# A change to a kernel

A Trainium2 kernel in raw Bass. Each change is traced through the code before it is run; then its result is given, and at the end why.

## The inputs

From the reference program:

~~~python
D_MODEL = 1024
BATCH = 1
SEQ = 1024
DEPTH = 1
DEC_BATCH = 8
DEC_SEQ = 4
PAST_LEN = 512
PAGE_SIZE = 128
HEAD_DIM = 64
MIX_W = D_MODEL
RW_W = MIX_W // 2
ATT_W = MIX_W - RW_W
RW_HEADS = RW_W // HEAD_DIM
ATT_HEADS = ATT_W // HEAD_DIM
IDX_HEADS = 4
IDX_DIM = 64
MAX_TOPK = 256
Q_BLOCK = 128
W_LORA = 64
A_LORA = 64
G_LORA = 128
GN_EPS = 64e-5
LN_EPS = 1e-5
D_FF = 11 * D_MODEL // 4
CONV_W = 3
NUM_BUCKETS = 32
MAX_DISTANCE = 128
DEEPNORM_ALPHA = (2 * DEPTH) ** 0.25
DEEPNORM_BETA = (8 * DEPTH) ** -0.25
SHIFT_COLS = 3 * RW_W + W_LORA + A_LORA + G_LORA
ATT_COLS = 3 * ATT_W + IDX_HEADS * IDX_DIM + IDX_DIM + IDX_HEADS
IN_COLS = SHIFT_COLS + ATT_COLS
kernel_name = 'rwkv7_dsa_hybrid_step'
~~~

The reference program's inputs, by name, type and shape:

~~~text
x_prompt: float32 [1, 1024, 1024]
x_sample: float32 [8, 4, 1024]
cache_k: float32 [1, 40, 128, 8, 64]
cache_v: float32 [1, 40, 128, 8, 64]
cache_kidx: float32 [1, 40, 128, 64]
page_table: int32 [8, 4]
state_wkv: float32 [1, 8, 8, 64, 64]
state_shift: float32 [1, 8, 1, 1792]
state_conv: float32 [1, 8, 2, 2816]
rel_bias: float32 [32, 8]
w_in: float32 [1, 1024, 3652]
shift_mu: float32 [1, 1792]
rw_w0: float32 [1, 512]
rw_w_up: float32 [1, 64, 512]
rw_a0: float32 [1, 512]
rw_a_up: float32 [1, 64, 512]
rw_g_up: float32 [1, 128, 512]
rw_k_k: float32 [1, 512]
rw_k_a: float32 [1, 512]
rw_r_k: float32 [1, 8, 64]
rw_gn_g: float32 [1, 512]
rw_gn_b: float32 [1, 512]
w_out: float32 [1, 1024, 1024]
ln1_g: float32 [1, 1024]
ln1_b: float32 [1, 1024]
ffn_w_up: float32 [1, 1024, 5632]
ffn_conv_w: float32 [1, 3, 2816]
ffn_conv_b: float32 [1, 2816]
ffn_w_down: float32 [1, 2816, 1024]
ln2_g: float32 [1, 1024]
ln2_b: float32 [1, 1024]
~~~

## The kernel

This version passes the check below. Parts that the changes do not touch are left out, as marked.

~~~python
import math
from contextlib import ExitStack
import numpy as np
import concourse.bass as bass
from concourse import mybir
F32 = mybir.dt.float32
F16 = mybir.dt.float16
I32 = mybir.dt.int32
U32 = mybir.dt.uint32
ALU = mybir.AluOpType
ACT = mybir.ActivationFunctionType
AX = mybir.AxisListType
# ... lines 13 to 21 left out
HP = H // 2
# ... lines 23 to 40 left out
C = 64
DC = math.exp(-0.5)
# ... lines 43 to 60 left out
class Banks:
    def __init__(self):
        self.names, self.by, self.nth = {}, [], []
    def add(self, name, by):
        assert name not in self.names
        self.names[name] = len(self.by)
        self.nth.append(self.by.count(by) + 1)
        self.by.append(by)
    def number(self, name):
        return self.names[name]
UNITS = [(j, hp) for j in range(TQ) for hp in range(HP)]
def blocks4(j):
    return [list(range(b, min(b + 4, j + 1))) for b in range(0, j + 1, 4)]
def pt_by(j, h, q):
    return "dve" if h % 2 == 1 and q == len(blocks4(j)) - 1 else "act"
SAMPLE_STEPS = {3: ("slogits", 0), 4: ("sexp", 0), 10: ("slogits", 1), 11: ("sexp", 1),
                14: ("sprobs", 0), 16: ("svalues", 0), 17: ("sheads", 0),
                18: ("sprobs", 1), 20: ("svalues", 1), 21: ("sheads", 1)}
# ... lines 79 to 85 stand in the diff
PAGES_AHEAD = 14
BIAS_BY = ("dve", "act")
BIAS_STEPS = {4: ("sbias", 0), 6: ("sbias", 1)}
def att_order():
    n = len(UNITS)
    steps = [("lg", 0), ("ex", 0)]
    for u in range(n + 1):
        if u + 1 < n:
            steps.append(("lg", u + 1))
        if u in SAMPLE_STEPS:
            steps.append(SAMPLE_STEPS[u])
        if u >= 1:
            steps.append(("av", u - 1))
        if u < n:
            steps.append(("pt", u))
        if u >= 1:
            steps.append(("mx", u - 1))
        if u + 1 < n:
            steps.append(("ex", u + 1))
        for step in FIRST_ITEM.get(u, ()):
            steps.append(("rw", step))
    return steps
WI_STEP = (0, 1)
def plan_banks():
# ... lines 110 to 116 left out
    def token_rows(slab, by, first=1, ahead=None):
        for t in range(first if ahead is None else ahead):
            b.add(("row", slab, t), by)
        b.add(("part", slab), by)
        for t in (first, TQ, *range(first + 1, TQ)):
# ... lines 122 to 143 left out
    for kind, u in att_order():
# ... lines 145 to 164 left out
def sample_banks(b, kind, g):
    if kind == "slogits":
        for k in (1, 0):
            b.add(("slg", g, k), "dve")
    if kind == "sprobs":
        for k in range(2):
            b.add(("spt", g, k), "act")
    if kind == "svalues":
        b.add(("sav", g), "act")
    if kind == "sheads":
        b.add(("sat", g), "act")
# ... lines 176 to 192 stand in the diff
        items = {"p": k, "a": k - 1, "b": k - 2, "c": k - 3, "d": k - 4}
        for kind, who, *x in RW_PERIOD:
            if who == "z0":
                if k == 1:
                    steps.append((kind, 0))
                continue
            if who == "s":
# ... lines 200 to 210 stand in the diff
    "am": (("am", 0, "act"), ("am", 1, "act")), "wz": (("wz", 0, "act"), ("wz", 1, "act")),
# ... lines 212 to 218 stand in the diff
    "zload": tuple(("zload", c, "act") for c in range(HP)), "zout": tuple(("zout", c, "act") for c in range(HP)),
    "zst": tuple(("zst", c, "dve") for c in range(HP)), "zcen": (("zcen", "act"),), "zvar": (("zvar", "act"),)}
def rw_step_banks(b, kind, i, *x):
    for name, *y, by in RW_BANKS.get(kind, ()):
        b.add((name, i, *y), by)
    if kind == "ch":
        b.add(("ch", i, *x), "dve")
    if kind == "tl":
        b.add(("tl", i, *x), "act")
    if kind == "sm":
        for h in range(2):
            b.add(("sm", i, *x, h), "dve")
    if kind == "lp":
# ... lines 232 to 234 left out
    if kind == "lx":
# ... lines 236 to 240 left out
def ln1_order():
    steps = []
    for t in range(TQ + 1 + 2):
        if t == TQ - 2:
            steps.append(("part", t))
        if t <= TQ:
            steps.append(("row", t))
        if t >= 2:
            steps.append(("t1", t - 2))
        if t == TQ:
            steps += [("up", (0, 0)), ("up", (1, 0))]
        if t == TQ + 1:
            steps += [("up", (0, 1)), ("up", (1, 1))]
    return steps
# ... lines 255 to 272 left out
    for kind, t in ln1_order():
# ... lines 274 to 333 left out
for _name, _a in CONSTS.items():
# ... lines 335 to 337 left out
def rconstants():
    r = np.arange(P)
    f = np.float32
    j, t = r[:, None] % C, np.arange(C)[None, :]
    before, upto = j < t, j <= t
# ... lines 343 to 348 left out
    c["cen"] = (np.eye(P) - (r[:, None] // D == r[None, :] // D) / D).astype(f)
# ... lines 350 to 358 left out
for _name, _a in RCONSTS.items():
    RCONST_AT[_name] = (N_RCONST, _a.shape[1])
    N_RCONST += _a.shape[1]
def step_kernel(nc, i, o):
    ctx = ExitStack()
    with ctx:
# ... lines 365 to 484 left out
        filled = sem("filled")
# ... lines 486 to 525 left out
        def out_dma(eng, dst, src):
            outs[0] += 1
            return eng.dma_start(dst, src).then_inc(outs_done, 16)
        pages_in = [sem(f"pages_in{q}") for q in range(4)]
        wkv_out, wkvs_out, rconsts_in, rawl_in, raw_in, zr_in, s_in, lowrank_in, mx_ready = (sem(n) for n in (
            "wkv_out", "wkvs_out", "rconsts_in", "rawl_in", "raw_in", "zr_in", "s_in", "lowrank_in", "mx_ready"))
        derived_ready, state_placed, lor_scaled, lor_shifted, lor_ready = (sem(n) for n in (
            "derived_ready", "state_placed", "lor_scaled", "lor_shifted", "lor_ready"))
        scaled, shifted, gates_ready, sq_ready, ll_ready, exp_ready, rk_ready, norm_ready, p_done = (sem(n) for n in (
            "scaled", "shifted", "gates_ready", "sq_ready", "ll_ready", "exp_ready", "rk_ready", "norm_ready", "p_done"))
        lor_tanh = sem("lor_tanh")
# ... lines 537 to 545 stand in the diff
        def bcl(a, n):
            return a.unsqueeze(2).broadcast_to([a.shape[0], a.shape[1], n])
        def sample_attention_tensor(pe, mm, kind, g):
            def logits(g):
                b = open_bank(pe, ("slg", g, 1))
                mm(b[:, 0:NS], REP[0:NS, P * g:P * g + P], SIX[0:NS, PAST:LS], True, False)
                mm(b[:, 0:NS], HIREP[0:H * NT, :], SBIAS[0:H * NT, PAST:LS], False, False)
                for hp in range(HP):
                    for q in range(4):
                        last = mm(b[32 * q:32 * q + 32, 0:NS], QBD[:, 4 * g + q, hp, :], KTT[:, hp, T:TOK], False, hp == HP - 1)
                last.then_inc(filled, 1)
# ... lines 557 to 602 left out
        def sample_attention_scalar(act, kind, g):
            if kind == "sexp":
                act.wait_ge(snm_ready, g + 1)
                act.activation(SP[:, g, :], SP[:, g, :], ACT.Exp, bias=SST[:, g, 2:3],
# ... lines 607 to 676 left out
        LL, E2, TM, TM2, KK = (region(HT) for _ in range(5))
# ... lines 678 to 680 left out
        EX = region(8, C + 1)
# ... lines 682 to 689 left out
        NORM = [(YS, SQ, YC, RSTD, FO)] * (NI - 1) + [tuple(words(XT0 + HT * n, HT) for n in range(5))]
# ... lines 691 to 694 left out
        Y0 = region(4, 2, C)
# ... lines 696 to 700 left out
        SM = [words(a, 8, 4, C) for a in SETS]
        TL = [words(a + 2048, 4, 3, P) for a in SETS]
        AM = [words(a + 3584, 8, C) for a in SETS]
        AL = [[words(a + 4096 + 512 * n, 8, C) for n in range(2)] for a in SETS]
        WZ = [words(a + 4096, 8, P) for a in SETS]
        TI = [words(a + 5120, 4, 2, C) for a in SETS]
        XI = [words(a + 5632, 8, C) for a in SETS]
        PP = [words(a + 6144, 2, 4, C) for a in SETS]
# ... lines 709 to 727 left out
        ZLL, ZE2, ZE3, ZN, ZKK, ZKM = (region(HP, NS) for _ in range(6))
# ... lines 729 to 734 left out
        MSM, ML, M0T, EYE2 = rcon("msm"), rcon("ml", 5, C), rcon("m0t"), rcon("eye2")
        CEN, ZMSK, ZAM, EYE32, BSEL = (rcon(n) for n in ("cen", "zmsk", "zam", "eye32", "bsel"))
# ... lines 737 to 765 left out
        def rw_sync(sp, load_slab):
# ... lines 767 to 776 left out
            for n in range(2, NI):
                sp.wait_ge(shifted, 3 * n)
                rw_raw_dma(sp, n)
                if n == 2:
                    emptied(sp, ("zout", 0, HP - 1))
# ... lines 782 to 788 left out
                if n >= 5 and n % 2 == 1:
                    c = (n - 5) // 2
                    emptied(sp, ("ch", 2 * c + 1, 7))
                    sp.dma_start(o["wkv_p"][c], ST[:, 2 * TQ, :]).then_inc(wkv_out, 16)
            sp.wait_ge(p_done, NI)
            emptied(sp, ("bo", NI - 1))
            sp.wait_ge(filled, plan.number(("am", NI - 1, 1)) + 1)
            load_slab(SL_OUT)
            load_slab(SL_OUT + 1)
            for c in range(2, HP):
                emptied(sp, ("ch", 2 * c + 1, 7))
                sp.dma_start(o["wkv_p"][c], ST[:, 2 * TQ, :]).then_inc(wkv_out, 16)
        def rw_tensor(pe, mm, out_halves):
            low = {"zw": (BOTH[0], 0, WAUP), "za": (BOTH[1], 0, WAUP), "zg": (slice(0, P), 1, GUP)}
# ... lines 803 to 806 left out
            def gate(i):
# ... lines 808 to 815 left out
            def ss(i):
# ... lines 817 to 819 left out
                channel_sums("ss", i, ONES2, TM)
            def bo(i):
                pe.wait_ge(rk_ready, i + 1)
                channel_sums("bo", i, ONES2, TM)
            def tl(i, blk):
                if blk == 0:
                    pe.wait_ge(p_done, i + 1)
                b = open_bank(pe, ("tl", i, blk))
# ... lines 828 to 830 left out
            def score_products(i, bp):
                bs = [open_bank(pe, ("sm", i, bp, h)) for h in range(2)]
                for k in range(2):
                    for m in range(2):
                        t = slice(P * (2 * bp + k) + C * m, P * (2 * bp + k) + C * m + C)
                        for a, c0 in ((BE, 0), (GA, 2 * C)):
                            for h in range(2):
                                last = mm(bs[h][BOTH[m], 4 * C * k + c0:4 * C * k + c0 + 2 * C], a[BOTH[h], t],
                                          kr_pair(i)[BOTH[h], :, t], True, True)
                                if (k, m, c0) == (1, 1, 2 * C):
                                    last.then_inc(filled, 1)
            def am(i):
                bs = [open_bank(pe, ("am", i, h)) for h in range(2)]
                for k in range(4):
                    for m in range(2):
                        t = slice(P * k + C * m, P * k + C * m + C)
                        for h in range(2):
                            last = mm(bs[h][BOTH[m], C * k:C * k + C], KRB[BOTH[h], 0, t], BE[BOTH[h], t], True, True)
# ... lines 849 to 851 left out
            def bv(i):
                sm, tlq = SM[i % 2], TL[i % 2]
                if i == 0:
                    pe.wait_ge(rconsts_in, 16)
                emptied(pe, ("tl", i, 3))
                emptied(pe, ("sm", i, 1, 1))
                b = open_bank(pe, ("bv", i))
                for n, (k, h) in enumerate(units):
                    for s in BOTH:
                        last = mm(b[s, D * n:D * n + D], sm[s, n, 2, :], tlq[s, k, 0, D * h:D * h + D], True, True)
                last.then_inc(filled, 1)
            def level_products(i, l):
# ... lines 864 to 870 left out
                for w in range(4):
                    for e in range(2):
                        for m in range(2):
                            last = mm(bs[m][BOTH[e], C * w:C * w + C], al[BOTH[m], 2 * w + e, :], x[BOTH[m], 2 * w + e, :], True, True)
# ... lines 875 to 880 left out
            def level_update(i, l):
# ... lines 882 to 885 left out
                for w in range(4):
                    for m in range(2):
                        for e in range(2):
                            last = mm(bs[e][BOTH[m], C * w:C * w + C], ti[BOTH[e], w, m, :], pp[BOTH[e], m, w, :], True, True)
                            if (w, m) == (3, 1):
                                last.then_inc(filled, 1)
            def wz(i):
                x, kb = XI[i % 2], KB[i % 2]
                emptied(pe, ("bv", i))
# ... lines 895 to 901 left out
            def gh(i):
# ... lines 903 to 924 left out
            def ry(i):
                w, t, sm = WZ[i % 2], TL[i % 2], SM[i % 2]
                bs = [open_bank(pe, ("r", i, m)) for m in range(2)]
                for k in range(4):
                    for h in range(2):
                        for m in range(2):
                            last = mm(bs[m][BOTH[h], C * k:C * k + C], w[BOTH[m], 4 * h + k, 0:D], sm[BOTH[m], 4 * h + k, 1, :],
# ... lines 932 to 935 left out
                for k in range(4):
                    for h in range(2):
                        for m in range(2):
                            mm(bs[m][BOTH[h], C * k:C * k + C], t[BOTH[m], k, 0, D * h:D * h + D], sm[BOTH[m], 4 * h + k, 3, :],
                               True, False)
                    for h in range(2):
                        for m in range(2):
                            last = mm(bs[m][BOTH[h], C * k:C * k + C], w[BOTH[m], 4 * h + k, D:P], sm[BOTH[m], 4 * h + k, 1, :],
# ... lines 944 to 946 left out
            def ch(i, n):
# ... lines 948 to 951 left out
                else:
                    emptied(pe, ("ch", i, n - 1) if n else ("ch", i - 1, 7))
                b = open_bank(pe, ("ch", i, n))
# ... lines 955 to 957 left out
            def y(i):
                emptied(pe, ("r", i, 1))
                emptied(pe, ("ch", i, 6))
                b = open_bank(pe, ("y", i))
                for n in range(8):
                    for s in BOTH:
                        last = mm(b[s, C * n:C * n + C], ST[s, 8 * (i % 2) + n, :], RT3[s, n // 2, C * (n % 2):C * (n % 2) + C],
                                  True, True)
                last.then_inc(filled, 1)
            def cen(i):
                emptied(pe, ("y", i))
                channel_sums("cen", i, CEN, NORM[i][0])
            def var(i):
                emptied(pe, ("cen", i))
                channel_sums("var", i, ONES2, NORM[i][1])
            def zg(i):
                low_rank(i, "zg")
# ... lines 975 to 977 left out
            heads = [(e, h4) for e in range(2) for h4 in range(4)]
            pair_of = lambda e, h4: 2 * e + h4 // 2
            def zgate(_):
                pe.wait_ge(gup_in, 16)
                for name in ("zw", "za", "zg"):
                    s, q, up = low[name]
                    b = open_bank(pe, ("z" + name, 0))
                    for c in range(HP):
                        last = mm(b[:, NS * c:NS * c + NS], up[s, P * c:P * c + P], sampled(LOR[s, q, :]), True, True)
                    last.then_inc(filled, 1)
# ... lines 988 to 994 stand in the diff
                pe.wait_ge(zp_done, 1)
                b = open_bank(pe, ("ztl", 0))
                for n, a in enumerate((ZKR[:, :, 0, :], ZX[:, 8:12, :], ZBE, ZGA)):
                    for e, h4 in heads:
                        s = BOTH[h4 % 2]
                        last = mm(b[rows_of(h4), 4 * D * e + D * n:4 * D * e + D * n + D], a[s, pair_of(e, h4), :], IDN[s, s], True, True)
                last.then_inc(filled, 1)
            def zsm(_):
                b = open_bank(pe, ("zsm", 0))
                for n, a in enumerate((ZBE, ZGA)):
# ... lines 1005 to 1014 left out
            def za2(_):
                emptied(pe, ("ztl", 0))
                emptied(pe, ("zam", 0))
                b = open_bank(pe, ("za2", 0))
# ... lines 1019 to 1027 left out
            def zx(_):
                emptied(pe, ("zbv", 0))
                pe.wait_ge(zin_ready, 1)
                b = open_bank(pe, ("zx", 0))
# ... lines 1032 to 1035 left out
            def zwt(_):
                emptied(pe, ("zx", 0))
                bs = [open_bank(pe, ("zwt", 0, q)) for q in range(2)]
# ... lines 1039 to 1048 left out
            def zload(_):
                pe.wait_ge(s_in, 16 * 4 * HP)
                for c in range(HP):
                    b = open_bank(pe, ("zload", 0, c))
# ... lines 1053 to 1055 left out
            def zout(_):
                pe.wait_ge(zs_done, 1)
                for c in range(HP):
                    b = open_bank(pe, ("zout", 0, c))
# ... lines 1060 to 1062 left out
            def zws(_):
                emptied(pe, ("zload", 0, HP - 1))
                emptied(pe, ("zwt", 0, 1))
                for e in range(2):
                    b = open_bank(pe, ("zws", 0, e))
# ... lines 1068 to 1071 left out
            def zy(_):
# ... lines 1073 to 1079 left out
                pe.wait_ge(zu_ready, 2)
# ... lines 1081 to 1092 left out
            def zst(_):
                pe.wait_ge(zv_ready, 2)
                for c in range(HP):
                    e = c // 2
                    b = open_bank(pe, ("zst", 0, c))
                    for h in range(2):
                        r = rows_of(2 * (c % 2) + h)
                        mm(b[BOTH[h], :], ZTL[r, e, 1, :], ZUE[r, e, :], True, False)
                    for h in range(2):
                        r = rows_of(2 * (c % 2) + h)
                        last = mm(b[BOTH[h], :], ZTL[r, e, 2, :], ZVE[r, e, :], False, True)
                    last.then_inc(filled, 1)
            def zcen(_):
                pe.wait_ge(zy_ready, 1)
                channel_sums("zcen", 0, CEN, flat(ZY), P)
            def zvar(_):
                emptied(pe, ("zcen", 0))
# ... lines 1110 to 1116 stand in the diff
                    steps[kind](*at)
            return step
        def rw_scalar(act, link, split):
            def lmix(n):
                if n == 0:
                    act.wait_ge(rawl_in, 64)
                    act.wait_ge(derived_ready, 1)
                    act.wait_ge(state_placed, 1)
                act.activation(LOR[:, n, :], RAWL[:, n, 1:UC + 1], ACT.Copy, scale=OMMU[:, 12 + n:13 + n]).then_inc(lor_scaled, 1)
            def ltanh(n):
                act.wait_ge(lor_shifted, n + 1)
# ... lines 1128 to 1131 left out
            def scale(i, n):
# ... lines 1133 to 1138 left out
                if n == 2 and i:
                    act.wait_ge(filled, plan.number(("tl", i - 1, 3)) + 1)
                act.activation(dst, RAW[:, slot, 1:HT + 1], ACT.Copy, scale=OMMU[:, tile:tile + 1]).then_inc(scaled, 1)
            def gate(i):
                c = slice(i // 2, i // 2 + 1)
                b = wait_job(act, ("zw", i))
                act.activation(SG, b[:, :], ACT.Tanh, bias=W0H[:, c], scale=0.5).then_inc(freed["act"], 1)
                b = wait_job(act, ("za", i))
                act.activation(THA, b[:, :], ACT.Tanh, bias=A0H[:, c], scale=0.5).then_inc(freed["act"], 1)
                emptied(act, ("zw", i))
                act.activation(SG, SG, ACT.Copy, bias=0.5, scale=0.5).then_inc(gates_ready, 1)
            def square(i):
                act.wait_ge(shifted, 3 * i + 1)
# ... lines 1152 to 1162 stand in the diff
            def norm(i):
                act.activation(TM2, TM2, ACT.Exp, scale=-0.5).then_inc(norm_ready, 1)
            def tl(i, blk):
                if (i, blk) == (0, 0):
                    act.wait_ge(heads_lo, len(UNITS))
                if (i, blk) == (1, 0):
                    act.wait_ge(zp_done, 1)
                b = wait_job(act, ("tl", i, blk))
                act.activation(KB[i % 2][:, blk:8:4, 0, :], b[:, 0:P].rearrange("p (h i) -> p h i", h=2), ACT.Copy)
                act.activation(flat(TL[i % 2][:, blk, :, :]), b[:, P:512], ACT.Copy).then_inc(freed["act"], 1)
            def am(i):
                for h in range(2):
                    b = wait_job(act, ("am", i, h))
                    act.activation(flat(AM[i % 2][:, 4 * h:4 * h + 4, :]), b[:, 0:4 * C], ACT.Copy).then_inc(freed["act"], 1)
            def bv(i):
                b = wait_job(act, ("bv", i))
                act.activation(KB[i % 2][:, :, 1, :], b.rearrange("p (u i) -> p u i", i=D), ACT.Copy).then_inc(freed["act"], 1)
            def level_products(i, l):
                for m in range(2):
                    b = wait_job(act, ("p", i, l, m))
                    act.activation(flat(PP[i % 2][:, m, :, :]), b[:, 0:4 * C], ACT.Copy).then_inc(freed["act"], 1)
# ... lines 1184 to 1189 left out
            def ry(i):
                if i:
                    emptied(act, ("y", i - 1))
                for m in range(2):
                    b = wait_job(act, ("y0", i, m))
                    act.activation(Y0[:, :, m, :], b[:, 0:4 * C].rearrange("p (k t) -> p k t", t=C), ACT.Copy).then_inc(freed["act"], 1)
            def cen(i):
                if i:
                    emptied(act, ("zg", i - 1))
                b = wait_job(act, ("cen", i))
                act.activation(NORM[i][1], b[:, :], ACT.Square)
                act.activation(NORM[i][2], b[:, :], ACT.Copy).then_inc(freed["act"], 1)
            def var(i):
                b = wait_job(act, ("var", i))
                act.activation(NORM[i][3], b[:, :], ACT.Ln, bias=GNEPS, scale=1.0 / D).then_inc(freed["act"], 1)
            def rstd(i):
                emptied(act, ("var", i))
                act.activation(NORM[i][3], NORM[i][3], ACT.Exp, scale=-0.5).then_inc(rstd_ready, 1)
            def fo(i, n):
                if n < 2:
                    return
                emptied(act, ("zg", i))
                act.activation(MXH[0][:, i // 2, HT * (i % 2):HT * (i % 2) + HT], NORM[i][4], ACT.Copy, scale=XS).then_inc(fo_hi, 1)
            def zgate(_):
                emptied(act, ("zza", 0))
                link(act.activation(ZA, ZA, ACT.Tanh, scale=0.5))
# ... lines 1216 to 1231 stand in the diff
                b = wait_job(act, ("ztl", 0))
                v = b.rearrange("p (e q i) -> p e q i", e=2, i=D)
                act.activation(ZKB[:, :, 0, :], v[:, :, 0, :], ACT.Copy)
                act.activation(ZTL, v[:, :, 1:4, :], ACT.Copy).then_inc(freed["act"], 1)
            def za2(_):
                b = wait_job(act, ("za2", 0))
                act.activation(flat(ZA2), b[:, 0:2 * NS], ACT.Copy).then_inc(freed["act"], 1)
                b = wait_job(act, ("zbv", 0))
                act.activation(ZKB[:, :, 1, :], b[:, 0:2 * D].rearrange("p (e i) -> p e i", e=2), ACT.Copy).then_inc(freed["act"], 1)
            def zwt(_):
                for q in range(2):
                    b = wait_job(act, ("zwt", 0, q))
# ... lines 1244 to 1247 left out
            def zload(_):
                for c in range(HP):
                    b = wait_job(act, ("zload", 0, c))
                    act.activation(SZ[:, c, :], b[:, :], ACT.Copy).then_inc(freed["act"], 1)
            def zout(_):
                for c in range(HP):
                    b = wait_job(act, ("zout", 0, c))
                    act.activation(flat(XZ[:, c]), b[:, :], ACT.Copy).then_inc(freed["act"], 1)
            def zy(_):
                b = wait_job(act, ("zys", 0))
                act.activation(flat(ZY), b[:, 0:P], ACT.Copy).then_inc(freed["act"], 1)
            def zcen(_):
                b = wait_job(act, ("zcen", 0))
                act.activation(flat(ZSQ), b[:, 0:P], ACT.Square)
                act.activation(flat(ZYC), b[:, 0:P], ACT.Copy).then_inc(freed["act"], 1)
            def zvar(_):
                b = wait_job(act, ("zvar", 0))
                act.activation(flat(ZRS), b[:, 0:P], ACT.Ln, bias=GNEPS, scale=1.0 / D).then_inc(freed["act"], 1)
            def zrstd(_):
                emptied(act, ("zvar", 0))
                act.activation(ZRS, ZRS, ACT.Exp, scale=-0.5).then_inc(zr_ready, 1)
# ... lines 1269 to 1277 stand in the diff
                    steps[kind](*at)
            return step
        def rw_vector(dve, link):
            def derive(_):
                dve.tensor_scalar(OMMU, MU, -1.0, 1.0, ALU.mult, ALU.add)
                dve.tensor_scalar(W0H, W0, 0.5, None, ALU.mult)
                dve.tensor_scalar(A0H, A0, 0.5, None, ALU.mult)
                dve.tensor_scalar(KAPH, KAP, 0.5, None, ALU.mult)
                dve.tensor_scalar(OMKAH, KAP, -0.5, 1.0, ALU.mult, ALU.add)
                dve.memset(GNEPS, GN_EPS).then_inc(derived_ready, 1)
                link(dve.memset(RESET, 1.0))
                link(dve.memset(RESET[:, 0:HT:C], 0.0))
            def place(_):
                dve.wait_ge(rawl_in, 64)
                dve.memset(EX[:, :, 0:1], 1.0)
# ... lines 1293 to 1296 left out
            def lshift(n):
# ... lines 1298 to 1302 left out
            def ltanh(n):
# ... lines 1304 to 1306 left out
            def shift(i, n):
# ... lines 1308 to 1312 left out
                dve.scalar_tensor_tensor(dst, RAW[:, slot, 0:HT], MU[:, tile:tile + 1], dst, ALU.mult, ALU.add).then_inc(shifted, 1)
            def ss(i):
                b = wait_job(dve, ("ss", i))
                dve.tensor_scalar(TM2, b[:, :], 1e-24, None, ALU.max).then_inc(freed["dve"], 1)
            def scan(i):
                dve.wait_ge(gates_ready, i + 1)
                dve.tensor_tensor_scan(LL, RESET, SG, 0.0, ALU.mult, ALU.add).then_inc(ll_ready, 1)
            def km(i):
                c = slice(i // 2, i // 2 + 1)
                emptied(dve, ("za", i))
                dve.wait_ge(shifted, 3 * i + 3)
# ... lines 1324 to 1330 stand in the diff
                c, g = divmod(i, 2)
                e1, e3 = EX[:, :, 1:C + 1], EX[:, :, 0:C]
                v3 = lambda a: a.rearrange("p (n t) -> p n t", t=C)
                if n == 0:
                    dve.wait_ge(norm_ready, i + 1)
                    dve.wait_ge(exp_ready, i + 1)
                    if i:
                        dve.wait_ge(filled, plan.number(("am", i - 1, 1)) + 1)
                    dve.scalar_tensor_tensor(KK, KS, KKP[:, c:c + 1], TM2, ALU.mult, ALU.mult)
                    link(dve.tensor_tensor(GA, KM, E2, ALU.mult))
                if n == 1:
# ... lines 1342 to 1345 left out
                if n == 2:
                    dve.tensor_tensor(v3(KRB[:, 0, :]), v3(KK), e3, ALU.mult)
                    dve.tensor_copy(DCC[:, c, 8 * g:8 * g + 8], EX[:, :, C])
                    dve.scalar_tensor_tensor(BE, BE, 0.5, E2, ALU.mult, ALU.mult).then_inc(p_done, 1)
            def score_products(i, bp):
                if (i, bp) == (0, 0):
                    dve.wait_ge(masks_in, 16)
                for h in range(2):
                    b = wait_job(dve, ("sm", i, bp, h))
# ... lines 1355 to 1357 left out
            def xi(i):
# ... lines 1359 to 1361 left out
                emptied(dve, ("sm", i, 1, 1))
                link(dve.tensor_tensor(x, SM[i % 2][:, :, 0, :], bc(M0T, 8), ALU.mult))
                dve.tensor_tensor(x, bc(EYE2, 8), x, ALU.subtract).then_inc(xi_ready, 1)
            def level_update(i, l):
# ... lines 1366 to 1368 left out
                for e in range(2):
                    own = XI[i % 2][:, e:8:2, :].rearrange("p w (n x m) -> p w n x m", x=2, m=m)[:, :, :, 1, :]
                    b = wait_job(dve, ("x", i, l, e))
                    new = b[:, 0:4 * C].rearrange("p (w n x m) -> p w n x m", w=4, x=2, m=m)[:, :, :, 1, :]
                    dve.tensor_tensor(own, own, new, ALU.subtract).then_inc(freed["dve"], 1)
            def gh(i):
# ... lines 1375 to 1379 left out
                if i:
                    emptied(dve, ("ch", i - 1, 7))
# ... lines 1382 to 1387 left out
            def ry(i):
                for m in range(2):
                    b = wait_job(dve, ("r", i, m))
                    r0 = KRB[:, 1 + i % 2, :].rearrange("p (k t) -> p k t", t=P)
                    dve.tensor_tensor(RT3[:, :, C * m:C * m + C], b[:, 0:4 * C].rearrange("p (k t) -> p k t", t=C),
                                      r0[:, :, C * m:C * m + C], ALU.add).then_inc(freed["dve"], 1)
            def ch(i, n):
# ... lines 1395 to 1399 left out
                b = wait_job(dve, ("ch", i, n))
                dve.scalar_tensor_tensor(ST[:, 8 * g + n + 1, :], b[:, 0:D], DCC[:, c, 8 * g + n:8 * g + n + 1], HD3[:, n, :], ALU.mult,
                                         ALU.add).then_inc(freed["dve"], 1)
            def y(i):
                emptied(dve, ("y0", i, 1))
                if i == 0:
                    emptied(dve, ("zout", 0, HP - 1))
                b = wait_job(dve, ("y", i))
                dve.tensor_tensor(NORM[i][0], b[:, :], Y0.rearrange("p a b c -> p (a b c)"), ALU.add).then_inc(freed["dve"], 1)
            def fo(i, n):
# ... lines 1410 to 1416 left out
                if n == 2:
                    b = wait_job(dve, ("zg", i))
                    dve.scalar_tensor_tensor(FO, FO, GNB[:, c], b[:, :], ALU.add, ALU.mult).then_inc(freed["dve"], 1)
            def mxl(i):
                t = slice(HT * (i % 2), HT * (i % 2) + HT)
                if i == 4:
                    dve.wait_ge(filled, plan.number(("za", NI - 1)) + 1)
# ... lines 1424 to 1438 left out
            def zgate(_):
                b = wait_job(dve, ("zzw", 0))
                dve.tensor_tensor(ZA[:, 0:4], b[:, 0:P].rearrange("p (c t) -> p c t", t=NS), wide(W0), ALU.add).then_inc(freed["dve"], 1)
                b = wait_job(dve, ("zza", 0))
                dve.tensor_tensor(ZA[:, 4:8], b[:, 0:P].rearrange("p (c t) -> p c t", t=NS), wide(A0), ALU.add).then_inc(freed["dve"], 1)
            def zscan(_):
                dve.wait_ge(zg_ready, 1)
                link(dve.tensor_tensor_scan(flat(ZLL), ZRES, flat(ZA[:, 0:4]), 0.0, ALU.mult, ALU.add))
                dve.tensor_tensor(ZE3, ZLL, ZA[:, 0:4], ALU.subtract).then_inc(zll_ready, 1)
                link(dve.tensor_tensor(ZKK, KZ, wide(KKP), ALU.mult))
                dve.tensor_tensor(ZSQ, ZKK, ZKK, ALU.mult).then_inc(zsq_ready, 1)
            def zsquare(_):
                b = wait_job(dve, ("zss", 0))
                dve.tensor_scalar(flat(ZN), b[:, 0:P], 1e-24, None, ALU.max).then_inc(freed["dve"], 1)
            def zkm(_):
                link(dve.tensor_tensor(ZKM, ZA[:, 4:8], wide(KAP), ALU.mult))
                link(dve.tensor_tensor(ZKM, ZKM, wide(OMKA), ALU.add))
# ... lines 1456 to 1465 stand in the diff
                dve.tensor_tensor(ZKR[:, :, 0, :], ZKK, ZE3, ALU.mult)
                dve.tensor_tensor(ZKR[:, :, 1, :], RZ, ZE1, ALU.mult)
                dve.tensor_tensor(ZBE, ZBE, ZE2, ALU.mult)
                dve.tensor_tensor(ZGA, ZKM, ZE2, ALU.mult).then_inc(zp_done, 1)
            def zsm(_):
                b = wait_job(dve, ("zsm", 0))
                dve.tensor_tensor(ZSM.rearrange("p e q t -> p e (q t)"), b[:, 0:2 * P].rearrange("p (e n) -> p e n", e=2), bc(ZMSK, 2),
                                  ALU.mult).then_inc(freed["dve"], 1)
                b = wait_job(dve, ("zam", 0))
                dve.tensor_tensor(ZAMS, b[:, 0:2 * NS].rearrange("p (e n) -> p e n", e=2), bc(ZAM, 2), ALU.mult).then_inc(freed["dve"], 1)
                emptied(dve, ("zsm", 0))
                dve.tensor_tensor(ZIN, bc(EYE32, 2), ZSM[:, :, 0, :], ALU.subtract).then_inc(zin_ready, 1)
            def zx(_):
                dve.wait_ge(zin_ready, 1)
                b = wait_job(dve, ("zx", 0))
                dve.tensor_tensor(flat(ZXI), flat(ZIN), b[:, 0:2 * NS], ALU.add).then_inc(freed["dve"], 1)
            def zws(_):
                emptied(dve, ("zz", 0))
                for e in range(2):
                    b = wait_job(dve, ("zws", 0, e))
                    dve.tensor_tensor(per_entry(ZUE[:, e, :]), per_entry(b), bc(ZZ[:, e, :], NB), ALU.add).then_inc(freed["dve"], 1)
                emptied(dve, ("zws", 0, 1))
                for e in range(2):
                    u = per_entry(ZUE[:, e, :])
                    dve.tensor_tensor(u, u, bcl(BSEL, D), ALU.mult).then_inc(zu_ready, 1)
            def zy(_):
# ... lines 1492 to 1497 left out
                dve.sem_inc(zy_ready, 1)
            def zst(_):
                for c in range(HP):
                    b = wait_job(dve, ("zst", 0, c))
                    dve.tensor_tensor(SZ[:, c, :], SZ[:, c, :], b[:, :], ALU.add).then_inc(freed["dve"], 1)
                emptied(dve, ("zst", 0, HP - 1))
                for c in range(HP):
                    last = dve.tensor_tensor(per_entry(SZ[:, c, :]), per_entry(SZ[:, c, :]), bcl(ZE1[:, c, NT - 1:NS:NT], D), ALU.mult)
                last.then_inc(zs_done, 1)
            def zfo(_):
                dve.wait_ge(zr_ready, 1)
                link(dve.tensor_tensor(ZFO, ZYC, ZRS, ALU.mult))
                link(dve.tensor_tensor(ZFO, ZFO, wide(GNG), ALU.mult))
                link(dve.tensor_tensor(ZFO, ZFO, ZBON, ALU.add))
                link(dve.tensor_tensor(ZFO, ZFO, wide(GNB), ALU.add))
                dve.tensor_tensor(ZFO, ZFO, ZGG, ALU.mult).then_inc(zfo_ready, 1)
            def zmxl(_):
# ... lines 1515 to 1523 stand in the diff
                    steps[kind](*at)
            return step
        def rw_gpsimd(pool, split):
            def mask(i, l):
                pool.tensor_tensor(AL[i % 2][l % 2], AM[i % 2], bc(ML[:, l - 1, :], 8), ALU.mult).then_inc(al_ready[i % 2], 1)
            def am(i):
                if i == 0:
                    pool.wait_ge(rconsts_in, 16)
                emptied(pool, ("am", i, 1))
                mask(i, 1)
# ... lines 1534 to 1538 left out
            def wsplit(n):
                if n == 1:
                    emptied(pool, ("y", NI - 1))
                split(SL_OUT + n)
            def zwt(_):
                emptied(pool, ("ztl", 0))
                pool.wait_ge(filled, plan.number(("zload", 0, HP - 1)) + 1)
                for e in range(2):
                    pool.tensor_tensor(per_entry(ZVE[:, e, :]), bc(ZTL[:, e, 0, :], NB), bcl(BSEL, D), ALU.mult).then_inc(zv_ready, 1)
            steps = {"am": am, "lp": level_products, "split": wsplit, "zwt": zwt}
            def step(kind, *at):
                if kind in steps:
                    steps[kind](*at)
# ... lines 1552 to 1584 left out
        def sampled_up(a, first, n):
            return a[:, T + 2:UPW].rearrange("p (b x) -> p b x", x=NT + 2)[:, :, first:first + n]
# ... lines 1587 to 1594 left out
        def late_sync(sp, load_slab):
            emptied(sp, ("y", NI - 1))
# ... lines 1597 to 1892 left out
        def late_vector(dve, link):
# ... lines 1894 to 1904 left out
            for n, first in ((0, OUT_EARLY), (1, 1)):
                for t in range(first):
# ... lines 1907 to 1909 left out
                for t in (first, TQ, *range(first + 1, TQ)):
# ... lines 1911 to 2158 left out
        def parts(j):
# ... lines 2160 to 2162 left out
            if w > near:
                first = min(w - near, 2 * P)
                out.append((0, first, 0, 2 * P))
                if w - near > first:
                    out.append((first, w - near - first, 1, 0))
# ... lines 2168 to 2228 left out
        def _(pe):
# ... lines 2230 to 2284 left out
            def token_rows(w, lo, hi, part, first=1):
                sample_part(w, lo, hi)
                rows(w, lo, hi, ts=(first,))
                sample_sum(w, part)
                rows(w, lo, hi, ts=range(first + 1, TQ))
# ... lines 2290 to 2393 left out
        def _(act):
# ... lines 2395 to 2492 left out
            for kind, u in att_order():
# ... lines 2494 to 2505 left out
                if kind == "ex":
                    j, hp = UNITS[u]
                    for h2 in range(2):
                        n = 2 * u + h2
                        act.wait_ge(negmax_ready, u + 1)
                        act.activation(PB[:, u % 2, h2, 0:P * (j + 1)], PB[:, u % 2, h2, 0:P * (j + 1)], ACT.Exp, scale=-1.0,
# ... lines 2512 to 2755 left out
def lay_out(v):
    w = {k: np.asarray(a) for k, a in v.items()}
# ... lines 2758 to 2789 left out
    par.append(w["state_shift"][0, :, 0].T.reshape(RWT, P, NB).transpose(1, 0, 2).reshape(P, -1))
    par.append(w["state_conv"][0].reshape(NB * 2, FT, P).transpose(2, 1, 0).reshape(P, -1))
# ... lines 2792 to 2823 left out
def kernel(**inputs):
# ... lines 2825 to 2827 left out
    arrays = {name: np.ascontiguousarray(a) for name, a in lay_out(inputs).items()}
    ins = {name: nc.dram_tensor(name, a.shape, mybir.dt.from_np(a.dtype), kind="ExternalInput").ap()
           for name, a in arrays.items()}
    outs = {name: nc.dram_tensor(name, shape, F32, kind="ExternalOutput").ap() for name, shape in OUTS.items()}
# ... lines 2832 to 2834 left out
~~~

## The check

Each version is built for the chip and then run in the instruction-level simulator with its race detector on. The run must end, and the outputs must be finite and agree with the reference within bounds. A version can fail by a data race, a semaphore race, a deadlock, NaN or inf, wrong values, a read of memory that it has not written, or a refusal by the build. The simulator fills memory that was never written with NaN and refuses most reads of bytes that still belong to an earlier tile.

## Change 1, to the kernel above

~~~diff
--- before.py
+++ after.py
@@ -79,7 +79,7 @@
 FIRST_ITEM = {12: (("derive", 0),), 22: (("place", 0), ("lmix", 0)), 23: (("lmix", 1), ("lshift", 0)),
               24: (("lshift", 1), ("ltanh", 0), ("scale", 0, 0)), 25: (("ltanh", 1), ("scale", 0, 1), ("shift", 0, 0)),
               26: (("square", 0), ("scale", 0, 2), ("shift", 0, 1)), 27: (("ss", 0), ("ln", 0), ("shift", 0, 2)),
-              28: (("norm", 0), ("gate", 0)), 29: (("scan", 0),), 30: (("km", 0), ("fin", 0, 0)),
+              28: (("norm", 0), ("gate", 0)), 29: (("scan", 0), ("exp", 0, 0), ("exp", 0, 1)), 30: (("km", 0), ("fin", 0, 0)),
               31: (("fin", 0, 1), ("fin", 0, 2))}
 MASK_STEPS = {**{9 + n: (6, n) for n in range(5)}, **{15 + n: (7, n) for n in range(5)}}
 INDEX_BLOCKS = [(j, k0) for j in range(TQ) for k0 in range(0, P * (j + 1), 512)]
@@ -176,17 +176,19 @@
 NI = 2 * HP
 HT = T // 2
 RW_PERIOD = (
-    ("ch", "c", 0), ("lp", "b", 3), ("fo", "d", 0), ("fin", "a", 0), ("ch", "c", 1), ("lx", "b", 3), ("fo", "d", 1),
-    ("fin", "a", 1), ("ch", "c", 2), ("bo", "a"), ("lp", "b", 4), ("zg", "d"), ("out", "d", 3), ("out", "d", 4), ("fin", "a", 2), ("fo", "d", 2), ("scale", "p", 0), ("ch", "c", 3),
+    ("lp", "b", 3), ("exp", "a", 1), ("norm", "a"), ("ch", "c", 1), ("rstd", "d"), ("lx", "b", 3), ("fin", "a", 0),
+    ("ch", "c", 2), ("bo", "a"), ("lp", "b", 4), ("zg", "d"), ("fin", "a", 1), ("out", "d", 3), ("out", "d", 4), ("fin", "a", 2),
+    ("fo", "d", 0), ("fo", "d", 1), ("bon", "a"), ("fo", "d", 2), ("scale", "p", 0), ("ch", "c", 3),
     ("tl", "a", 0), ("tl", "a", 1), ("lx", "b", 4), ("shift", "p", 0), ("mxl", "d"), ("scale", "p", 1), ("ch", "c", 4), ("tl", "a", 2),
     ("tl", "a", 3), ("lp", "b", 5), ("shift", "p", 1), ("sm", "a", 0), ("ch", "c", 5), ("zshift", "z0"), ("sm", "a", 1), ("lx", "b", 5),
     ("am", "a"), ("scale", "p", 2), ("shift", "p", 2), ("gate", "p"), ("ch", "c", 6), ("wz", "b"), ("xi", "a"), ("square", "p"),
-    ("zgate", "z0"), ("bv", "a"), ("y", "c"), ("split", "s", 0), ("ch", "c", 7), ("out", "c", 0), ("lp", "a", 1), ("ss", "p"), ("zscan", "z0"), ("cen", "c"), ("out", "c", 1),
-    ("gh", "b"), ("scan", "p"), ("lx", "a", 1), ("zsquare", "z0"), ("var", "c"), ("out", "c", 2), ("km", "p"), ("zkm", "z0"), ("ry", "b"), ("lp", "a", 2),
-    ("ln", "p"), ("zln", "z0"), ("rstd", "c"), ("norm", "p"), ("znorm", "z0"), ("lx", "a", 2), ("zfin", "z0"), ("split", "s", 1))
-RW_SAMPLE = {("fin", 0): "ztl", ("fin", 1): "zsm", ("fin", 2): "zload", ("tl", 1): "za2", ("tl", 3): "zx", ("sm", 1): "zwt",
-             ("am",): "zws", ("xi",): "zy", ("bv",): "zst", ("lp", 1): "zcen", ("scan",): "zvar", ("lx", 1): "zout", ("km",): "zrstd",
-             ("lp", 2): "zfo", ("lx", 2): "zmxl"}
+    ("zgate", "z0"), ("bv", "a"), ("y", "c"), ("split", "s", 0), ("ch", "c", 7), ("out", "c", 0), ("lp", "a", 1), ("ss", "p"), ("zscan", "z0"),
+    ("ln", "p"), ("cen", "c"), ("out", "c", 1), ("lx", "a", 1), ("scan", "p"), ("gh", "b"), ("zsquare", "z0"), ("zln", "z0"), ("var", "c"),
+    ("out", "c", 2), ("lp", "a", 2), ("km", "p"), ("zkm", "z0"), ("ry", "b"), ("ch", "b", 0), ("lx", "a", 2), ("exp", "p", 0), ("zbo", "z0"),
+    ("zexp", "z0"), ("split", "s", 1))
+RW_SAMPLE = {(2, "lp", 3): ("zfin",), (2, "bo"): ("ztl",), (2, "bon"): ("zsm",), (2, "fin", 2): ("zload",), (2, "tl", 1): ("za2",),
+             (2, "tl", 3): ("zx",), (2, "sm", 1): ("zwt",), (2, "am"): ("zws",), (2, "xi"): ("zy",), (2, "bv"): ("zst",), (2, "lp", 1): ("zcen",),
+             (2, "lx", 1): ("zout",), (2, "gh"): ("zvar",), (2, "exp", 0): ("zrstd",), (3, "lx", 3): ("zfo",), (3, "tl", 1): ("zmxl",)}
 def rw_order():
     steps = []
     for k in range(1, NI + 4):
@@ -200,11 +202,11 @@
                 if k == NI + 1:
                     steps.append((kind, *x))
                 continue
-            if not 0 <= items[who] < NI or (kind == "out" and items[who] != NI - 1) or (kind == "fin" and k == 1):
+            first = k == 1 and who == "a" and kind in ("fin", "norm", "exp")
+            if not 0 <= items[who] < NI or (kind == "out" and items[who] != NI - 1) or first:
                 continue
             steps.append((kind, items[who], *x))
-            if k == 2 and (kind, *x) in RW_SAMPLE:
-                steps.append((RW_SAMPLE[kind, *x], 0))
+            steps += [(name, 0) for name in RW_SAMPLE.get((k, kind, *x), ())]
     return steps
 RW_BANKS = {
     "gate": (("zw", "act"), ("za", "act")), "ss": (("ss", "dve"),), "bo": (("bo", "dve"),), "bv": (("bv", "act"),),
@@ -212,7 +214,7 @@
     "gh": (("g", 0, "dve"), ("g", 1, "dve"), ("h", 0, "dve"), ("h", 1, "dve")),
     "ry": (("r", 0, "dve"), ("r", 1, "dve"), ("y0", 0, "act"), ("y0", 1, "act")),
     "y": (("y", "dve"),), "cen": (("cen", "act"),), "var": (("var", "act"),), "zg": (("zg", "dve"),),
-    "zgate": (("zzw", "dve"), ("zza", "dve"), ("zzg", "act")), "zsquare": (("zss", "dve"),), "zkm": (("zbo", "dve"),),
+    "zgate": (("zzw", "dve"), ("zza", "dve"), ("zzg", "act")), "zsquare": (("zss", "dve"),), "zbo": (("zbo", "dve"),),
     "ztl": (("ztl", "act"),), "zsm": (("zsm", "dve"), ("zam", "dve")), "za2": (("za2", "act"), ("zbv", "act")),
     "zx": (("zx", "dve"),), "zwt": (("zwt", 0, "act"), ("zwt", 1, "act"), ("zz", "act")),
     "zws": (("zws", 0, "dve"), ("zws", 1, "dve")), "zy": (("zys", "act"), ("zyu", 0, "dve"), ("zyu", 1, "dve")),
@@ -537,9 +539,9 @@
         ones2_in, masks_in, gup_in = sem("ones2_in"), sem("masks_in"), sem("gup_in")
         xi_ready, st0_ready, rstd_ready, fo_hi = (sem(n) for n in ("xi_ready", "st0_ready", "rstd_ready", "fo_hi"))
         al_ready = [sem("al_ready_even"), sem("al_ready_odd")]
-        (zg_ready, zll_ready, zexp_ready, zsq_ready, zrk_ready, zn_ready, zp_done, zin_ready, zu_ready, zv_ready, zy_ready, zs_done,
+        (zg_ready, zll_ready, zexp_ready, zsq_ready, zrk_ready, zp_done, zin_ready, zu_ready, zv_ready, zy_ready, zs_done,
          zr_ready, zfo_ready, zfo_hi, z_done) = (sem(n) for n in (
-            "zg_ready", "zll_ready", "zexp_ready", "zsq_ready", "zrk_ready", "zn_ready", "zp_done", "zin_ready", "zu_ready",
+            "zg_ready", "zll_ready", "zexp_ready", "zsq_ready", "zrk_ready", "zp_done", "zin_ready", "zu_ready",
             "zv_ready", "zy_ready", "zs_done", "zr_ready", "zfo_ready", "zfo_hi", "z_done"))
         def bc(a, n):
             return a.unsqueeze(1).broadcast_to([a.shape[0], n, a.shape[1]])
@@ -988,7 +990,7 @@
             def zsquare(_):
                 pe.wait_ge(zsq_ready, 1)
                 channel_sums("zss", 0, ONES2, flat(ZSQ), P)
-            def zkm(_):
+            def zbo(_):
                 pe.wait_ge(zrk_ready, 1)
                 channel_sums("zbo", 0, ONES2, flat(ZSQ), P)
             def ztl(_):
@@ -1110,7 +1112,7 @@
                 channel_sums("zvar", 0, ONES2, flat(ZSQ), P)
             steps = {"gate": gate, "ss": ss, "bo": bo, "tl": tl, "sm": score_products, "am": am, "bv": bv, "lp": level_products,
                      "lx": level_update, "wz": wz, "gh": gh, "ry": ry, "ch": ch, "y": y, "cen": cen, "var": var, "zg": zg, "out": out,
-                     "zgate": zgate, "zsquare": zsquare, "zkm": zkm, "ztl": ztl, "zsm": zsm, "za2": za2, "zx": zx, "zwt": zwt,
+                     "zgate": zgate, "zsquare": zsquare, "zbo": zbo, "ztl": ztl, "zsm": zsm, "za2": za2, "zx": zx, "zwt": zwt,
                      "zws": zws, "zy": zy, "zst": zst, "zcen": zcen, "zvar": zvar, "zload": zload, "zout": zout}
             def step(kind, *at):
                 if kind in steps:
@@ -1152,11 +1154,13 @@
                 if i:
                     act.wait_ge(filled, plan.number(("bo", i - 1)) + 1)
                 act.activation(TM, KS, ACT.Square, scale=KKP[:, i // 2:i // 2 + 1]).then_inc(sq_ready, 1)
-            def scan(i):
-                act.wait_ge(ll_ready, i + 1)
-                ll = LL.rearrange("p (n t) -> p n t", t=C)
-                act.activation(EX[:, :, 1:C + 1], ll, ACT.Exp, scale=-DC)
-                act.activation(E2, LL, ACT.Exp, scale=DC).then_inc(exp_ready, 1)
+            def exp(i, n):
+                if n == 0:
+                    act.wait_ge(ll_ready, i + 1)
+                    ll = LL.rearrange("p (n t) -> p n t", t=C)
+                    act.activation(EX[:, :, 1:C + 1], ll, ACT.Exp, scale=-DC)
+                if n == 1:
+                    act.activation(E2, LL, ACT.Exp, scale=DC).then_inc(exp_ready, 1)
             def ln(i):
                 emptied(act, ("ss", i))
                 link(act.activation(TM2, TM2, ACT.Ln))
@@ -1216,16 +1220,15 @@
                 act.activation(ZA, ZA, ACT.Copy, bias=0.5, scale=0.5).then_inc(zg_ready, 1)
                 b = wait_job(act, ("zzg", 0))
                 act.activation(flat(ZGG), b[:, 0:P], ACT.Copy).then_inc(freed["act"], 1)
-            def zscan(_):
+            def zexp(_):
                 act.wait_ge(zll_ready, 1)
                 act.activation(ZE1, ZLL, ACT.Exp, scale=-DC)
                 act.activation(ZE2, ZLL, ACT.Exp, scale=DC)
-                act.activation(ZE3, ZE3, ACT.Exp, scale=-DC).then_inc(zexp_ready, 1)
+                act.activation(ZE3, ZE3, ACT.Exp, scale=-DC)
+                act.activation(ZN, ZN, ACT.Exp, scale=-0.5).then_inc(zexp_ready, 1)
             def zln(_):
                 emptied(act, ("zss", 0))
                 link(act.activation(ZN, ZN, ACT.Ln))
-            def znorm(_):
-                act.activation(ZN, ZN, ACT.Exp, scale=-0.5).then_inc(zn_ready, 1)
             def wsplit(n):
                 split(SL_OUT + n)
             def ztl(_):
@@ -1269,9 +1272,9 @@
             def zfo(_):
                 act.wait_ge(zfo_ready, 1)
                 act.activation(MXH[0][:, :, T:TOK], ZFO, ACT.Copy, scale=XS).then_inc(zfo_hi, 1)
-            steps = {"lmix": lmix, "ltanh": ltanh, "scale": scale, "gate": gate, "square": square, "scan": scan, "ln": ln, "norm": norm, "tl": tl, "am": am, "bv": bv,
+            steps = {"lmix": lmix, "ltanh": ltanh, "scale": scale, "gate": gate, "square": square, "exp": exp, "ln": ln, "norm": norm, "tl": tl, "am": am, "bv": bv,
                      "lp": level_products, "wz": wz, "ry": ry, "cen": cen, "var": var, "rstd": rstd, "fo": fo,
-                     "zgate": zgate, "zscan": zscan, "zln": zln, "znorm": znorm, "split": wsplit, "ztl": ztl, "za2": za2, "zwt": zwt,
+                     "zgate": zgate, "zexp": zexp, "zln": zln, "split": wsplit, "ztl": ztl, "za2": za2, "zwt": zwt,
                      "zy": zy, "zcen": zcen, "zvar": zvar, "zrstd": zrstd, "zfo": zfo, "zload": zload, "zout": zout}
             def step(kind, *at):
                 if kind in steps:
@@ -1324,7 +1327,7 @@
                 link(dve.tensor_scalar(KM, THA, KAPH[:, c], OMKAH[:, c], ALU.mult, ALU.add))
                 link(dve.tensor_tensor(KM, KM, KS, ALU.mult))
                 dve.scalar_tensor_tensor(TM, RS, RKP[:, c], KM, ALU.mult, ALU.mult).then_inc(rk_ready, 1)
-            def bo(i):
+            def bon(i):
                 b = wait_job(dve, ("bo", i))
                 dve.tensor_tensor(BON[:, i % 3, :], b[:, :], VS, ALU.mult).then_inc(freed["dve"], 1)
             def fin(i, n):
@@ -1456,10 +1459,10 @@
                 dve.tensor_tensor(ZSQ, RZ, wide(RKP), ALU.mult)
                 link(dve.tensor_tensor(ZKM, ZKM, KZ, ALU.mult))
                 dve.tensor_tensor(ZSQ, ZSQ, ZKM, ALU.mult).then_inc(zrk_ready, 1)
+            def zbo(_):
                 b = wait_job(dve, ("zbo", 0))
                 dve.tensor_tensor(ZBON, b[:, 0:P].rearrange("p (c t) -> p c t", t=NS), VZ, ALU.mult).then_inc(freed["dve"], 1)
             def zfin(_):
-                dve.wait_ge(zn_ready, 1)
                 dve.wait_ge(zexp_ready, 1)
                 link(dve.tensor_tensor(ZKK, ZKK, ZN, ALU.mult))
                 link(dve.tensor_tensor(ZBE, ZKK, ZA[:, 4:8], ALU.mult))
@@ -1515,9 +1518,9 @@
                 dve.wait_ge(zfo_ready, 1)
                 dve.wait_ge(zfo_hi, 1)
                 dve.scalar_tensor_tensor(MXL[0][:, :, T:TOK], ZFO, XS, MXH[0][:, :, T:TOK], ALU.mult, ALU.subtract).then_inc(z_done, 1)
-            steps = {"derive": derive, "place": place, "lshift": lshift, "ltanh": ltanh, "shift": shift, "ss": ss, "scan": scan, "km": km, "bo": bo, "fin": fin, "sm": score_products, "xi": xi,
+            steps = {"derive": derive, "place": place, "lshift": lshift, "ltanh": ltanh, "shift": shift, "ss": ss, "scan": scan, "km": km, "bon": bon, "fin": fin, "sm": score_products, "xi": xi,
                      "lx": level_update, "gh": gh, "ry": ry, "ch": ch, "y": y, "fo": fo, "mxl": mxl, "zshift": zshift, "zgate": zgate,
-                     "zscan": zscan, "zsquare": zsquare, "zkm": zkm, "zfin": zfin, "zsm": zsm, "zx": zx, "zws": zws, "zy": zy, "zst": zst,
+                     "zscan": zscan, "zsquare": zsquare, "zkm": zkm, "zbo": zbo, "zfin": zfin, "zsm": zsm, "zx": zx, "zws": zws, "zy": zy, "zst": zst,
                      "zfo": zfo, "zmxl": zmxl}
             def step(kind, *at):
                 if kind in steps:
~~~

### Trace

1. Hunks in order.
- FIRST_ITEM[29] gains `("exp",0,0)` and `("exp",0,1)`.
- RW_PERIOD is reordered. `norm` goes from "p" to "a" and `rstd` from "c" to "d". The scalar `scan` becomes `exp` in two parts. `ch` 0 goes from "c" to "b". `bon` and `zbo` are new, `gh` and `ln` move, and the z steps are re-keyed.
- RW_SAMPLE is keyed by period. rw_order skips fin, norm and exp for "a" at k=1.
- The bank entry `zkm` becomes `zbo`. Semaphore `zn_ready` goes.
- Tensor `zkm` is renamed `zbo`. Scalar `scan` is split (EX, then E2 with `exp_ready`), and `znorm` folds into `zexp`.
- Vector `bo` is renamed `bon`, `zbo` is split from `zkm`, and `zfin` loses one wait. The dispatch dicts follow.

2. Does each step occur exactly once per item? Item 0 gets norm at 28 and both exps at 29, and the `first` test removes the repeats at k=1. Item 1 gets `exp(1,0)` at k=1 ("p") and `exp(1,1)`, `norm(1)` at k=2 ("a"). The last item, NI-1=7, gets `exp(7,0)` at k=7 and `exp(7,1)` at k=8. `rstd(7)` is at k=11, the last of `range(1, NI+4)`, ahead of `fo(7,0)`. `ch(0,0)` is at k=2 and `ch(7,0)` at k=9. Each count is one.

3. Does separating EX from E2 leave LL, EX or E2 exposed? `exp(i,0)` waits `ll_ready` i+1. That increment is on the scan, which the vector queue runs after `fin(i-1,2)`, the last reader of EX. `exp(i,1)` reads LL a period later. The next writer of LL, scan(i+1), follows `fin(i,0)`, which waits `exp_ready, i + 1`, and that increment is now on the E2 instruction. ScalarE is strict FIFO, so EX precedes it. Item 0: `exp_ready` reaches 1 before `fin(0,0)` at slot 30. The last LL reader is therefore covered.

4. TM2: `ss` writes it (vector), `ln` applies Ln under `link`, and `norm` applies Exp one period later. Its printed writers between are none, because the next `ss` comes after `fin(i,0)`, which waits `norm_ready, i + 1`. `ln` waits `emptied(act, ("ss", i))`, and its new place follows `ss p`. Same result for ZN: Ln under link in `zln`, Exp in `zexp`, and the latter carries `zexp_ready`. That one increment replaces `zn_ready`.

5. Freed counts: the vector must free banks in the order they are added. Bank `bo` is added at step "bo" and consumed at "bon". Added between them are `lp b 4` (scalar consumer), `zg d` (dve), `ztl` and `zload` (act). `zg` is consumed at `fo` n==2, which stands after `bon`. `zsm` is keyed to (2,"bon"), so it is added and consumed after it. Order bo, zg holds on both sides. `out d` exists only for k=11, where "a" is out of range. `zbo` is added and consumed in one step, and the tensor dict carries the name too. After `ry` come the `ch` banks; r0 and r1 are taken in `ry` first. Scalar: cen, var, lp a 2, y0 match. At k=2, zcen, zout, zvar match as well.

6. BON has three slots. `bon(i)` at k=i+1 writes slot i%3, which `fo(i-3)` of the same period may read. `fo` d 0 and d 1 stand before `bon`. `fo` n==2 shows only FO, GNB and the zg bank. For i=3, k=4: fo(0,0), fo(0,1), bon(3), fo(0,2). Part of `fo`'s body (1410 to 1416) is left out, yet it precedes the n==2 lines, which read no BON; whether an unconditional read stands there is not shown.

7. `bon` reads VS, and `fin(a,2)` now stands before it, so `p_done` no longer implies that read is over. The next writer of VS is `scale(i,2)`, guarded by `plan.number(("tl", i - 1, 3))`, and besides opening its bank `tl` waits only `p_done`. Could the scalar overwrite VS while `bon(i-1)` still reads? For i=1 that wait alone does not order them.

8. Follow the scalar queue: before `scale p 2` it runs `am a`, with `wait_job(act, ("am", i, h))`. The tensor queue fills am after `ch c 5`, whose `emptied(pe, ("ch", i, n - 1))` needs vector `ch c 4`, which is behind `bon`. That covers k>=3. For k=1 there is no ch. There bo(0) has number x, tl x+1..x+4, sm x+5..x+8, am x+9. PSUM has 8 banks, so opening a bank for x+8 must reuse one; with numbering in rotation it is bo's, freed only by `bon(0)`. For k=2 more banks (lp, ztl, zload, zsm) lie between. Thus am filled implies bon complete. The rotation code itself is not printed.

9. `ch(i,0)` one period earlier. It writes ST[8g+1]. y(i-2), which read that slot, was taken by the vector in period i+1; y(i-1) reads the other half and is also earlier. HD3 comes from `gh(i)`, still ahead in the same period. `gh` waits `("ch", i - 1, 7)`, and `ch c 7` is still ahead of `gh b`. DCC comes from `fin(i,2)`, a period earlier. Lines 948 to 951 and 1395 to 1399 are left out.

10. `rstd(i)` in period i+4, between `var(i)` (period i+3) and `fo(i,0)`. The next write of RSTD is var(i+1), later in period i+4 than `fo(i,1)`. `cen` waits `("zg", i - 1)` emptied, which follows those reads. Items 6 and 7 use different buffers.

11. Sample chain. `zfin` at k=2 after `lp(0,3)`: its inputs come from zshift, zgate, zscan, zkm and zexp in period 1. It precedes `ztl` (tensor waits `zp_done`) and scalar tl(1,0), which waits `zp_done, 1`. ZSQ: vector `zsquare` waits on zss before `zkm` overwrites it, and the tensor `zbo` waits `zrk_ready`. `zout` waits `zs_done` from zst, earlier. `zvar` waits zcen. `zrstd` precedes vector `zfo` at k=3, and `zmxl` waits `zfo_hi`, whose scalar `zfo` is at lx 3. All of these precede `y(0)`. `zload` now runs before zsm; for its data zload needs s_in, and zsm on the tensor queue what `zp_done` covers. No wait for data in this chain points forward.

12. Arithmetic is unaltered: the same formulas on the same operands, with no new shape or space.

13. Weighing: no printed line yields a fault. The riskiest access is the late VS read in `bon` against `scale(i,2)`, closed by the scalar's `wait_job(act, ("am", i, h))` through the bank reuse and the ch chain. Next is `ch(i,0)` early, partly unprinted. The forecast is that it passes.

Verdict before the run: it passes the check (chance of passing: 83 in 100).

### Result

The version passed the check. It also gave the right result on a Trainium2 chip.

## Why change 1 passed

A near version failed with a data race:

~~~text
PsumBankConflict: PSUM bank conflict (core 0): DVE READ(bank0) and the earlier PE WRITE(bank0) both use PSUM bank 0, partitions 0-31, and nothing orders them: the earlier instruction is PE instruction #3493 and engine DVE is only synchronized with PE instructions through #3485.
Prior Instruction I-5590 :  PE Matmult out=[dt.float32@bank0_set+384:[[512, 128], [1, 128]]] in=[dt.float32@arena_set+29184:[[53200, 128], [1, 128]], dt.float32@arena_set+34852:[[53200, 128], [1, 128]]] start_tensor_calc=True stop_tensor_calc=True is_transpose=True tile_size=(128, 128) tile_position=(0, 0)  update:S[filled]++1
[cut]
~~~

From that version to this one:

~~~diff
--- before.py
+++ after.py
@@ -187,5 +187,5 @@
     ("out", "c", 2), ("lp", "a", 2), ("km", "p"), ("zkm", "z0"), ("ry", "b"), ("ch", "b", 0), ("lx", "a", 2), ("exp", "p", 0), ("zbo", "z0"),
     ("zexp", "z0"), ("split", "s", 1))
-RW_SAMPLE = {(2, "lp", 3): ("zfin",), (2, "bo"): ("ztl",), (2, "lp", 4): ("zsm",), (2, "fin", 2): ("zload",), (2, "tl", 1): ("za2",),
+RW_SAMPLE = {(2, "lp", 3): ("zfin",), (2, "bo"): ("ztl",), (2, "bon"): ("zsm",), (2, "fin", 2): ("zload",), (2, "tl", 1): ("za2",),
              (2, "tl", 3): ("zx",), (2, "sm", 1): ("zwt",), (2, "am"): ("zws",), (2, "xi"): ("zy",), (2, "bv"): ("zst",), (2, "lp", 1): ("zcen",),
              (2, "lx", 1): ("zout",), (2, "gh"): ("zvar",), (2, "exp", 0): ("zrstd",), (3, "lx", 3): ("zfo",), (3, "tl", 1): ("zmxl",)}
@@ -540,7 +540,7 @@
         xi_ready, st0_ready, rstd_ready, fo_hi = (sem(n) for n in ("xi_ready", "st0_ready", "rstd_ready", "fo_hi"))
         al_ready = [sem("al_ready_even"), sem("al_ready_odd")]
-        (zg_ready, zll_ready, zexp_ready, zsq_ready, zrk_ready, zn_ready, zp_done, zin_ready, zu_ready, zv_ready, zy_ready, zs_done,
+        (zg_ready, zll_ready, zexp_ready, zsq_ready, zrk_ready, zp_done, zin_ready, zu_ready, zv_ready, zy_ready, zs_done,
          zr_ready, zfo_ready, zfo_hi, z_done) = (sem(n) for n in (
-            "zg_ready", "zll_ready", "zexp_ready", "zsq_ready", "zrk_ready", "zn_ready", "zp_done", "zin_ready", "zu_ready",
+            "zg_ready", "zll_ready", "zexp_ready", "zsq_ready", "zrk_ready", "zp_done", "zin_ready", "zu_ready",
             "zv_ready", "zy_ready", "zs_done", "zr_ready", "zfo_ready", "zfo_hi", "z_done"))
         def bc(a, n):
~~~

The easiest place to break is the freeing order of PSUM banks consumed by the vector engine. `Banks.add` gives each bank its place among those of its consumer (`self.by.count(by) + 1`), and `freed["dve"]` is a bare count, so the vector engine must free banks in the order they are added. This rule comes from the code.

At k=2 the tensor engine adds bank `bo` at step `bo`, but the vector engine frees it only at `bon`. The entry `(2, "bon"): ("zsm",)` puts `zsm` and `zam` behind it on both sides.

The near version had `(2, "lp", 4): ("zsm",)`. There the vector engine frees `zsm` and `zam` before `bon`, so the count stands for `bo` while that bank is still unread. From `bo` = n follow `ztl` n+1, the `lp` banks (at least the two `p` banks; their list is left out), `zsm`, `zam` and four `zload` banks, all added before `bon`. With two to four `lp` banks, n+8 is a `zload` bank, and in an eight-bank rotation it reuses the bank of `bo`. The message fits: a DVE read of bank0 against a PE transpose at +384 with `filled` incremented, likely `zload` over `bo`; it does not name the pair.

The other differing hunk only drops the unused `zn_ready`. This version passed in the simulator and, separately, on the chip.

The trace in hindsight. The forecast was right. Step 5 decided it: it compared add order with consume order and noted that `zsm`, keyed to (2,"bon"), is "added and consumed after it". The recounts hold: am at x+9 for item 0, `rstd(7)` at k=11, y(i-2) in period i+1. Step 8 assumed the bank rotation, whose code is left out; step 6 left the unprinted part of `fo` open and step 9 the unprinted parts of `ch`. The clean run shows no race on VS, BON or ST under this order. Step 13 ranked the VS read riskiest; the near run shows that the `bo` and `zsm` order broke sooner.

To carry over. When a reorder separates filling a bank from reading it and freeing is a bare count per engine, list every bank of that consumer added in between and check that it is also freed later, including steps inserted by a side table such as `RW_SAMPLE`.
